# A change to a kernel

A Trainium2 kernel in Tile for eight cores. Each change is traced through the code before it is run; then its result is given, and at the end why.

## The inputs

From the reference program:

~~~python
D_MODEL = 1024
BATCH = 1
SEQ = 256
DEPTH = 2
HEAD_DIM = 64
N_BRANCH = 4
ROPE_THETA = 500000.0
PARTIAL_ROT = HEAD_DIM // 4
Q_BLOCK = 128
NORM_EPS = 1e-6
DSA_HEADS = 4
IDX_HEADS = 8
IDX_DIM = 32
IDX_ROT = IDX_DIM // 4
DSA_TOPK_MAX = 256
SB_HEADS = 4
MOBA_HEADS = 4
MOBA_BLOCK = 256
MOBA_TOPK = 3
MOBA_Q_BLOCK = 64
MLA_HEADS = 4
MLA_Q_RANK = 256
MLA_KV_RANK = 128
MLA_NOPE = 64
MLA_ROPE = 32
MLA_V = 64
BRANCH_WIDTH = 4 * HEAD_DIM
D_FF = 4 * D_MODEL
IN_WIDTHS = (
    DSA_HEADS * HEAD_DIM, DSA_HEADS * HEAD_DIM, DSA_HEADS * HEAD_DIM,
    IDX_HEADS * IDX_DIM, IDX_DIM, IDX_HEADS,
    SB_HEADS * HEAD_DIM, SB_HEADS * HEAD_DIM, SB_HEADS * HEAD_DIM,
    MOBA_HEADS * HEAD_DIM, MOBA_HEADS * HEAD_DIM, MOBA_HEADS * HEAD_DIM,
    MLA_Q_RANK, MLA_KV_RANK, MLA_ROPE,
    N_BRANCH * D_MODEL,
)
N_IN = sum(IN_WIDTHS)
kernel_name = 'hybrid_gated_sparse_sb_moba_mla'
_drawn_inputs = setup_float32
def setup_float32(seed: int = 0) -> dict:
    key = jax.random.key(0)
    ks = jax.random.split(key, 14)
    f32 = jnp.float32
    def nrm(k, shape, scale):
        return jax.random.normal(k, shape, f32) * scale
    return {
        'x': nrm(ks[0], (BATCH, SEQ, D_MODEL), 1.0),
        'norm_mix': 1.0 + nrm(ks[1], (DEPTH, D_MODEL), 0.05),
        'w_in': nrm(ks[2], (DEPTH, D_MODEL, N_IN), D_MODEL ** -0.5),
        'b_gate': nrm(ks[3], (DEPTH, N_BRANCH, D_MODEL), 0.1),
        'mla_q_norm': 1.0 + nrm(ks[4], (DEPTH, MLA_Q_RANK), 0.05),
        'mla_kv_norm': 1.0 + nrm(ks[5], (DEPTH, MLA_KV_RANK), 0.05),
        'w_uq': nrm(ks[6], (DEPTH, MLA_Q_RANK, MLA_HEADS * (MLA_NOPE + MLA_ROPE)), MLA_Q_RANK ** -0.5),
        'w_ukv': nrm(ks[7], (DEPTH, MLA_KV_RANK, MLA_HEADS * (MLA_NOPE + MLA_V)), MLA_KV_RANK ** -0.5),
        'w_branch': nrm(ks[8], (DEPTH, N_BRANCH, BRANCH_WIDTH, D_MODEL), BRANCH_WIDTH ** -0.5),
        'w_out': nrm(ks[9], (DEPTH, D_MODEL, D_MODEL), D_MODEL ** -0.5),
        'norm_mlp': 1.0 + nrm(ks[10], (DEPTH, D_MODEL), 0.05),
        'w_up': nrm(ks[11], (DEPTH, D_MODEL, D_FF), D_MODEL ** -0.5),
        'w_down': nrm(ks[12], (DEPTH, D_FF, D_MODEL), D_FF ** -0.5),
        'norm_final': 1.0 + nrm(ks[13], (D_MODEL,), 0.05),
    }
def setup_float32(seed=0):
    import zlib
    import numpy as np
    out = dict(_drawn_inputs(seed))
    spreads = {}
    factors = {'mla_q_norm': 8.0, 'mla_kv_norm': 4.388}
    for name, (base, spread) in spreads.items():
        noise = np.random.default_rng([zlib.crc32(name.encode()), seed]).standard_normal(out[name].shape)
        drawn = base * np.exp(spread * noise) if base else spread * noise
        out[name] = jnp.asarray(drawn.astype(out[name].dtype))
    for name, factor in factors.items():
        out[name] = (out[name] * factor).astype(out[name].dtype)
    return out
def setup_inputs():
    return {k: jnp.asarray(v).astype(jnp.bfloat16) for k, v in setup_float32(0).items()}
~~~

## The kernel

This version passes the check below. Parts that the changes do not touch are left out, as marked.

~~~python
import ml_dtypes
import numpy as np
import concourse.bass as bass
from concourse import mybir
F32 = mybir.dt.float32
F16 = mybir.dt.float16
I32 = mybir.dt.int32
BF = mybir.dt.bfloat16
ACT = mybir.ActivationFunctionType
ALU = mybir.AluOpType
AX = mybir.AxisListType
CORES = ("core_a", "core_b", "hbm")
GROUPS = [list(range(8))]
S, D = 256, 1024
EPS = 1e-6
NEG = -1e30
REPL = -3e38
def input_shard_spec():
    return {
        "w_branch": (None, None, None, CORES),
        "b_gate": (None, None, CORES),
        "w_out": (None, None, CORES),
        "w_up": (None, None, CORES),
        "w_down": (None, CORES, None),
    }
def _tables():
    pos = np.arange(S, dtype=np.float32)[:, None]
    def cs(n):
        inv = (1.0 / (np.float32(500000.0) ** (np.arange(0, n, 2, dtype=np.float32) / np.float32(n)))).astype(np.float32)
        ang = (pos * inv[None, :]).astype(np.float32)
        c, s = np.cos(ang), np.sin(ang)
        return np.concatenate([c, c, s, -s], axis=1)
    return np.concatenate([cs(16), cs(8), cs(32)], axis=1).astype(np.float32)
def _masks():
    s = np.arange(S)
    causal = np.where(s[None, :] <= s[:, None], 0.0, NEG)
    past = np.where(s[None, :] < s[:, None], 0.0, NEG)
    return np.stack([causal, past], axis=1).astype(ml_dtypes.bfloat16)
def kernel(tc, ins, outs):
# ... lines 40 to 51 left out
    BR = (2, 1, 3, 0)
    SYNC = mybir.DependencyInfo(mybir.DependencyClass.Sync, mybir.DependencyReason.DATA)
# ... lines 54 to 65 left out
    ):
        def ps(shape, dt=F32):
            return ppr.tile(shape, dt, name="ps", tag="ps")
        def ps_k():
            return ppk.tile([128, 512], F32, name="psw", tag="psw")
        def ps_q():
            return ppq.tile([128, 512], F32, name="psq", tag="psq")
        def ps_g():
            return ppg.tile([128, 2, 256], F32, name="psg", tag="psg")
        def ts(eng, out, in0, s1, s2=None, op0=ALU.mult, op1=ALU.bypass):
            if s2 is None:
                return eng.tensor_scalar(out=out, in0=in0, scalar1=s1, scalar2=None, op0=op0)
            return eng.tensor_scalar(out=out, in0=in0, scalar1=s1, scalar2=s2, op0=op0, op1=op1)
        def tt(eng, out, a, b, op=ALU.mult):
            return eng.tensor_tensor(out=out, in0=a, in1=b, op=op)
        W = []
        for l in range(2):
            W.append({
                "wa": wp.tile([128, 8, 1288], BF, name=f"wa{l}"),
                "uq": wp.tile([128, 2, 96], BF, name=f"uq{l}"),
                "ukv": wp.tile([128, 128], BF, name=f"ukv{l}"),
                "wg": wp.tile([128, 8, 4, 128], BF, name=f"wg{l}"),
                "wb": wp.tile([128, 2, 4, 128], BF, name=f"wb{l}"),
                "wo": wp.tile([128, 8, 128], BF, name=f"wo{l}"),
                "wu": wp.tile([128, 8, 512], BF, name=f"wu{l}"),
                "wd": wp.tile([128, 4, 1024], BF, name=f"wd{l}"),
            })
        def dma(o, i):
            return lambda: nc.sync.dma_start(out=o, in_=i)
        def issue(loads, after=None):
            for f in loads:
                d = f()
                if after is not None:
                    tc.add_manual_dep(d.ins, after.ins.name, SYNC, reason="load after")
        def attn_loads(l):
            w = W[l]
            wi = ins["w_in"][l].rearrange("(k p) c -> p k c", p=128)
            wa = w["wa"]
            def three(col, bases):
                return [
                    dma(wa[:, :, col + 64 * i:col + 64 * i + 64], wi[:, :, bass.ds(sh * 64 + base, 64)])
                    for i, base in enumerate(bases)
                ]
            return (
                [dma(wa[:, :, 0:296], wi[:, :, 768:1064])]
                + [dma(wa[:, 4 * i:4 * i + 4, 296:712], wi[:, 4 * i:4 * i + 4, 2600:3016]) for i in range(2)]
                + three(712, (256, 2088, 1320))
                + three(1096, (0, 1832, 1064))
                + [
                    dma(w["uq"][:], ins["w_uq"][l].rearrange("(k p) c -> p k c", p=128)[:, :, bass.ds(sh * 96, 96)]),
                    dma(w["ukv"][:], ins["w_ukv"][l][:, bass.ds(sh * 128, 128)]),
                ]
                + three(904, (512, 2344, 1576))
            )
        def gate_loads(l):
            wi = ins["w_in"][l].rearrange("(k p) c -> p k c", p=128)
            return [dma(W[l]["wg"][:, :, n, :], wi[:, :, bass.ds(scid + (3016 + 1024 * n), 128)]) for n in BR]
        def proj_loads(l):
            w = W[l]
            return [
                dma(w["wb"][64 * (b % 2):64 * (b % 2) + 64, b // 2, :, :],
                    ins["w_branch"][l][BR[b]].rearrange("(h p) c -> p h c", p=64))
                for b in range(4)
            ] + [dma(w["wo"][:], ins["w_out"][l].rearrange("(k p) c -> p k c", p=128))]
        def mlp_loads(l):
            w = W[l]
            wu = ins["w_up"][l].rearrange("(k p) c -> p k c", p=128)
            wd = ins["w_down"][l].rearrange("(k p) c -> p k c", p=128)
            return [dma(w["wu"][:, 2 * i:2 * i + 2, :], wu[:, 2 * i:2 * i + 2, :]) for i in range(4)] + [
                dma(w["wd"][:, i:i + 1, :], wd[:, i:i + 1, :]) for i in range(4)
            ]
        x_nat = sp.tile([128, 2, D], BF, name="x_nat", tag="big2")
        grow = cp.tile([48, 128], BF, name="grow")
        growm = cp.tile([16, 128], BF, name="growm")
        tabk = cp.tile([128, 2, 112], F32, name="tabk")
        tabq = cp.tile([128, 112], F32, name="tabq")
        maskb = cp.tile([128, 2, 256], BF, name="maskb")
        x_own = cp.tile([128, 2, 128], BF, name="x_own")
        A, G, P, M = attn_loads(0), gate_loads(0), proj_loads(0), mlp_loads(0)
# ... lines 145 to 149 left out
        onesf = cp.tile([128, 128], F32, name="onesf")
        nc.vector.memset(onesf[:], 1.0)
        act0 = cp.tile([128, 1], F32, name="act0")
# ... lines 153 to 165 left out
        issue(G[2:3])
        issue(P[0:4])
        issue(G[3:4])
        L1 = attn_loads(1)
        later = {
            "proj": P[4:] + M[0:4],
            "wo": M[4:7],
            "up": M[7:8] + L1[0:3],
            "part": L1[3:5],
            "xn0": L1[5:6],
            "xn1": L1[6:] + gate_loads(1) + proj_loads(1) + mlp_loads(1),
        }
        onesb = cp.tile([128, 512], BF, name="onesb")
        nc.vector.memset(onesb[:], 1.0)
        wide1 = cp.tile([128, 1152], BF, name="wide1")
        identf = cp.tile([128, 128], F32, name="identf")
# ... lines 182 to 186 left out
        mhalf = cp.tile([128, 3], F32, name="mhalf")
        nc.gpsimd.memset(mhalf[:], -0.5)
        zeros = cp.tile([128, 256], F32, name="zeros")
        nc.gpsimd.memset(zeros[:], 0.0)
        cum = cp.tile([128, 257], F32, name="cum")
        nc.gpsimd.memset(cum[:, 256:257], 1.0)
        ident16 = cp.tile([128, 128], F16, name="ident16")
        identb = cp.tile([128, 128], BF, name="identb")
        nc.vector.tensor_copy(out=identb[:], in_=identf[:])
        nc.vector.tensor_copy(out=ident16[:], in_=identf[:])
        maskC, maskS = maskb[:, 0, :], maskb[:, 1, :]
        def warm(n):
            pw = ps_g()
            for _ in range(n):
                nc.tensor.matmul(pw[:].rearrange("p a b -> p (a b)"), lhsT=onesb[:, 0:128], rhs=onesb[:], start=True, stop=True)
# ... lines 202 to 204 left out
        reg0 = cp.tile([128, 1], F32, name="reg0")
# ... lines 206 to 209 left out
        gmix = cp.tile([128, 16], F32, name="gmix")
        nc.vector.tensor_copy(out=gmix[:], in_=pgm)
        ss0 = cp.tile([128, 2], F32, name="ss0")
        xsq = sp.tile([128, D], BF, name="xsq")
        def square_x(t):
            nc.scalar.activation(out=xsq[:], in_=x_nat[:, t, :], func=ACT.Square, accum_out=ss0[:, t:t + 1])
        for t in range(2):
            square_x(t)
        h0 = mp.tile([128, 2, 8, 128], F16, name="xg_0")
# ... lines 219 to 227 left out
        gf = cp.tile([128, 48], F32, name="gf")
        bgh = cp.tile([128, 8], F32, name="bgh")
        gown = cp.tile([128, 4], F32, name="gown")
        ghalf = cp.tile([128, 2], F32, name="ghalf")
        gq = cp.tile([128, 4], F32, name="gq")
        def setup_gains():
            pgr = ps_q()[:, 0:24].bitcast(BF)
            nc.tensor.transpose(pgr[:, 0:38], grow[0:38, :], identb[0:38, 0:38])
            nc.vector.tensor_copy(out=gf[:, 0:38], in_=pgr[:, 0:38])
            ts(nc.vector, gq[:], gf[:, 32:36], 96.0 ** -0.5)
        def setup_gains_late():
            ts(nc.vector, bgh[:], gf[:, 24:32], 0.5)
            nc.vector.tensor_copy(out=gown[:, 0:1], in_=gf[:, bass.ds(vpid, 1)])
            nc.vector.tensor_copy(out=gown[:, 1:2], in_=gf[:, bass.ds(vpid + 8, 1)])
            nc.vector.tensor_copy(out=gown[:, 2:3], in_=gmix[:, bass.ds(vpid + 8, 1)])
            nc.vector.tensor_copy(out=gown[:, 3:4], in_=gf[:, bass.ds(vpid + 16, 1)])
            ts(nc.vector, ghalf[:], gown[:, 0:2], 0.5)
        def rsqrt(v, n, name):
            y = sp.tile([128, 3], F32, name=name)
            tt(nc.gpsimd, y[:, 0:n], v, mhalf[:, 0:n], ALU.pow)
            return y
        def rope_ops(dst, src, C, Sn, shape, n, name, eng=nc.vector):
            a = sp.tile([128] + shape + [2 * n], F32, name=name + "_a")
            b = sp.tile([128] + shape + [2 * n], F32, name=name + "_b")
            return [
                lambda: tt(eng, a[:], src, C),
                lambda: tt(eng, b[:], src, Sn),
                lambda: tt(eng, dst[..., 0:n], a[..., 0:n], b[..., n:2 * n], ALU.add),
                lambda: tt(eng, dst[..., n:2 * n], a[..., n:2 * n], b[..., 0:n], ALU.add),
            ]
        def run(*lists):
            for i in range(max(len(x) for x in lists)):
                for x in lists:
                    if i < len(x):
                        x[i]()
        def first(l, hT):
            wa = W[l]["wa"]
            f = {"p_ik": ps([128, 2, 32]), "p_ck": ps_g()[:, 0, :]}
            def ik(t):
                for k in range(8):
                    nc.tensor.matmul(
                        f["p_ik"][:, t, :], lhsT=hT[:, t, k, :], rhs=wa[:, k, 256:288], start=(k == 0), stop=(k == 7)
                    )
            def ck(t):
                for k in range(8):
                    nc.tensor.matmul(
                        f["p_ck"][:, 128 * t:128 * t + 128], lhsT=wa[:, k, 552:680], rhs=hT[:, t, k, :], start=(k == 0), stop=(k == 7)
                    )
            def ck_all(k0, k1):
                for k in range(k0, k1):
                    nc.tensor.matmul(
                        f["p_ck"].rearrange("p (h q) -> p h q", h=2), lhsT=wa[:, k, 552:680], rhs=hT[:, :, k, :],
                        start=(k == 0), stop=(k == 7)
                    )
            def key(t, k0=0, k1=8):
                if "pk" not in f:
                    f["pk"] = ps_k()[:, 0:448].rearrange("p (t c) -> p t c", t=2)
                for k in range(k0, k1):
                    nc.tensor.matmul(
                        f["pk"][:, t, :], lhsT=hT[:, t, k, :], rhs=wa[:, k, 680:904], start=(k == 0), stop=(k == 7)
                    )
            f.update(ik=ik, ck=ck, ck_all=ck_all, key=key)
            return f
        def layer(l, hT, xres, cc, sems, dst, ss, f):
# ... lines 292 to 294 left out
            def send(outt, src, i, **pat):
                inc = cc.remote_dma_broadcast_einops(outt, src, remote_sem=sems[i], **pat)
                cc.wait_inc(sems[i], inc, acquire=[outt])
            def hq(k):
                return hT[:].rearrange("p h k q -> p (h k q)")[:, k * 128:k * 128 + 1152][:, bass.ds(tr, 128)]
            def hall(k):
                return hT[:, :, k, :]
            def v2(ap):
                return ap.rearrange("p (h q) -> p h q", h=2)
# ... lines 304 to 307 left out
            ik16 = sp.tile([128, 2, 4, 32], F16, name="ik16")
            ra = sp.tile([128, 2, 8], F32, name="rik_a")
            rb_ = sp.tile([128, 2, 8], F32, name="rik_b")
# ... lines 311 to 317 left out
            vx = sp.tile([128, 3], F32, name="vx")
            if l == 0:
                ss3 = ss
            else:
                ss3 = sp.tile([128, 2], F32, name="ss3")
# ... lines 323 to 328 left out
            iq16 = sp.tile([128, 8, 32], F16, name="iq16")
# ... lines 330 to 334 left out
            iw = sp.tile([128, 8], F32, name="iw")
            nc.scalar.copy(out=iw[:], in_=p_q1[:, 288:296])
            run(riq[2:4])
            dgr = sp.tile([128, 2, 128], F16, name="dgr_rb")
            for t in range(2):
                ts(nc.vector, dgr[:, t, :], ident16[:], rs[:, t:t + 1])
            p_q2 = ps_q()
            def latent_q(j):
                for k in range(8):
                    nc.tensor.matmul(
                        p_q2[:, 128 * j:128 * j + 128], lhsT=wa[:, k, 296 + 128 * j:424 + 128 * j], rhs=hq(k), start=(k == 0), stop=(k == 7)
                    )
            if l == 1:
                f["ck"](1)
                latent_q(0)
            else:
                warm(2)
            iT = sp.tile([128, 4, 128], F16, name="iT")
# ... lines 353 to 362 left out
            dg = sp.tile([128, 8, 128], F16, name="dg")
            def diag(eng, *heads):
                for hh in heads:
                    ts(eng, dg[:, hh, :], ident16[:], iw[:, hh:hh + 1])
# ... lines 367 to 373 left out
            cT = sp.tile([128, 256], F32, name="cT")
            sqc = sp.tile([128, 4, 128], BF, name="sqc")
            cTs = sp.tile([128, 2, 256], BF, name="cTs")
            qTs = sp.tile([128, 2, 256], BF, name="qTs")
            def split(o, i):
                nc.gpsimd.tensor_copy(out=o[:, 0, :], in_=i)
                tt(nc.gpsimd, o[:, 1, :], i, o[:, 0, :], ALU.subtract)
            def latent_k():
                nc.scalar.mul(out=cT[:], in_=p_ck, mul=gf[:, 36 + l:37 + l])
                nc.scalar.activation(out=sqc[:, 0:2, :].rearrange("p a b -> p (a b)"), in_=p_ck, func=ACT.Square, scale=2.0 ** 0.5)
                split(cTs, cT[:])
            if l == 1:
                latent_k()
            rel = sp.tile([128, 8, 256], F16, name="rel", tag="big1")
# ... lines 388 to 416 left out
            tks = sp.tile([128, 2, 32], F32, name="tks")
            for t in range(2):
                ts(nc.vector, tks[:, t, :], tabk[:, t, 0:32], rs[:, t:t + 1])
            rq8 = sp.tile([128, 1], F32, name="rq8")
            ts(nc.vector, rq8[:], rs[:, 2:3], 0.125)
            tqs = sp.tile([128, 32], F32, name="tqs")
# ... lines 423 to 426 left out
            wk = sp.tile([128, 256], F32, name="wk")
            m8 = sp.tile([128, 8, 8], F32, name="m8")
            tks_ = []
            for i in range(8):
                src = p_sc if i == 0 else wk[:]
                tks_.append(lambda i=i, src=src: nc.vector.max(out=m8[:, i, :], in_=src))
                tks_.append(lambda i=i, src=src: nc.vector.match_replace(
                    out=wk[:], in_to_replace=m8[:, i, :], in_values=src, imm_value=REPL))
            def tk(*fill):
                tks_.pop(0)()
                for f in fill:
                    f()
# ... lines 439 to 443 left out
            vn = sp.tile([128, 3], F32, name="vn")
            st = sp.tile([128, 3], F32, name="st")
            nc.scalar.mul(out=st[:], in_=p_st[:, 0:3], mul=1.0 / 256)
            evx = sp.tile([128, 3], F32, name="evx")
# ... lines 448 to 450 left out
            qT = sp.tile([128, 2, 128], F32, name="qT")
# ... lines 452 to 460 left out
            kk16 = sp.tile([128, 2, 192], F16, name="kk16")
            krs = sp.tile([128, 2, 32], F32, name="krs")
            qq16 = sp.tile([128, 192], F16, name="qq16")
            def kview(ap):
                return ap.rearrange("p t (h c) -> p t h c", c=64)[:, :, :, 0:16]
            kvq = sp.tile([128, 3, 160], F32, name="kvq")
# ... lines 467 to 478 left out
            for t in range(2):
                nc.scalar.mul(out=kk16[:, t, :], in_=pk[:, t, 32:224], mul=rs[:, t:t + 1])
            tk(rq[0], rq[1])
            if l == 0:
                setup_gains_late()
            nc.scalar.mul(out=qq16[:], in_=p_q2[:, 256:448], mul=rq8[:, 0:1])
            tk(rk[2], rk[3], rq[2], rq[3])
            while len(tks_) > 2:
# ... lines 487 to 501 left out
            qrs = sp.tile([128, 32], F32, name="qrs")
# ... lines 503 to 507 left out
            vd16 = sp.tile([128, 2, 64], F16, name="vd16")
            nc.gpsimd.tensor_copy(out=vd16[:], in_=kvq[:, 0:2, 0:64])
            pgs = []
            p_v = ps_g()[:].rearrange("p a b -> p (a b)")[:, 0:384].rearrange("p (t c) -> p t c", t=2)
            def values(t, k0=0, k1=8):
                for k in range(k0, k1):
                    nc.tensor.matmul(
                        p_v[:, t, :], lhsT=hT[:, t, k, :], rhs=wa[:, k, 904:1096], start=(k == 0), stop=(k == 7)
                    )
            values(0)
            v16 = sp.tile([128, 2, 192], F16, name="v16")
            def value_copy(t):
                nc.scalar.mul(out=v16[:, t, :], in_=p_v[:, t, :], mul=rs[:, t:t + 1])
            value_copy(0)
            pb_ = ps_q()[:, 0:256]
            nc.tensor.matmul(pb_, lhsT=onesb[:, 0:128], rhs=dgr[:].rearrange("p a b -> p (a b)"), start=True, stop=True)
            pgs.append(ps_g())
            def gate_view(b):
                return pgs[b // 2][:, b % 2, :]
            gate_q = [(b, k) for b in range(4) for k in range(8)]
            def gate_mm(n):
                for _ in range(min(n, len(gate_q))):
                    b, k = gate_q.pop(0)
                    nc.tensor.matmul(v2(gate_view(b)), lhsT=wg[:, k, BR[b], :], rhs=hall(k), start=(k == 0), stop=(k == 7))
            p_d, p_o0 = ps_k()[:, 0:256], ps_k()[:, 0:128]
            nc.tensor.matmul(p_d, lhsT=identb[:], rhs=maskC, start=True, stop=False)
            gate_mm(4)
            ptk = ps([128, 6, 128], F16)
            for t in range(2):
                nc.tensor.transpose(ptk[:, t, :], kk16[:, t, 0:128], ident16[:])
# ... lines 538 to 541 left out
            kT = sp.tile([128, 6, 128], F16, name="kT")
# ... lines 543 to 549 left out
            p_m = ps([128, 256])
            nc.tensor.matmul(p_m[:], lhsT=kT[64:128, 2, :], rhs=kmT[64:128, :], start=True, stop=True)
            nc.tensor.matmul(p_d, lhsT=kT[0:64, 2, :], rhs=kmT[0:64, :], start=False, stop=True)
            p_s = ps([128, 256])
            nc.tensor.matmul(p_s[:], lhsT=identb[:], rhs=maskS, start=True, stop=False)
            nc.tensor.matmul(p_s[:], lhsT=kT[0:64, 5, :], rhs=ksT, start=False, stop=True)
            rT = sp.tile([96, 3, 128], F32, name="rT")
            nc.scalar.copy(out=rT[:], in_=ptr[:])
            rb = sp.tile([128, 256], F32, name="rb")
            nc.scalar.copy(out=rb[:], in_=pb_)
            es = sp.tile([128, 256], F32, name="es")
            nc.scalar.activation(out=es[:], in_=p_s[:], func=ACT.Tanh, scale=0.5)
            fail = sp.tile([128, 256], F32, name="fail")
# ... lines 563 to 567 left out
            values(1)
            p_o1 = ps_q()[:, 0:128]
            gates = sp.tile([128, 4, 256], F32, name="gates")
            def gate_in(b):
                tt(nc.vector, gates[:, b, :], gate_view(b), rb[:])
            def gate_out(b):
                n = BR[b]
                nc.scalar.activation(
                    out=gates[:, b, :], in_=gates[:, b, :], func=ACT.Tanh, scale=0.5, bias=bgh[:, 4 * l + n:4 * l + n + 1]
                )
            def row_max(p_l, mask, name):
                ld = sp.tile([128, 256], F32, name="ld" + name)
                nm = sp.tile([128, 1], F32, name="nm" + name)
                nc.vector.tensor_tensor_reduce(
                    out=ld[:], in0=p_l, in1=mask, scale=-1.0, scalar=3e38, op0=ALU.add, op1=ALU.min, accum_out=nm[:]
                )
                return ld, nm
            def exps(ld, nm, name):
                pe = sp.tile([128, 256], F16, name="pe" + name)
                rsum = sp.tile([128, 1], F32, name="rsum" + name)
                nc.scalar.activation(out=pe[:], in_=ld[:], func=ACT.Exp, bias=nm[:, 0:1], scale=-1.0, accum_out=rsum[:])
                return pe, rsum
            def normed(pe, rsum, name):
                ri = sp.tile([128, 1], F32, name="ri" + name)
                pn = sp.tile([128, 256], F16, name="pn" + name)
                return [
                    lambda: nc.vector.reciprocal(out=ri[:], in_=rsum[:]),
                    lambda: ts(nc.vector, pn[:], pe[:], ri[:, 0:1]),
                ], pn
            def p_trans(pn):
                ptp = ps([128, 2, 128], F16)
                for t in range(2):
                    nc.tensor.transpose(ptp[:, t, :], pn[:, t * 128:(t + 1) * 128], ident16[:])
                return ptp
            def p_copy(ptp, name, eng):
                pT = sp.tile([128, 2, 128], F16, name="pT" + name)
                (nc.scalar.copy if eng is nc.scalar else eng.tensor_copy)(out=pT[:], in_=ptp[:])
                return pT
            def pv(pT, v, dst_ps, base):
                for t in range(2):
                    nc.tensor.matmul(dst_ps[base:base + 64, :], lhsT=v(t), rhs=pT[:, t, :], start=(t == 0), stop=(t == 1))
            maskD = sp.tile([128, 256], BF, name="maskD")
            def mask_topk():
                ts(nc.vector, maskD[:], wk[:], -2e38, NEG, ALU.is_gt, ALU.mult)
            if l == 0:
                tk()
                tk()
                mask_topk()
            ld_m = row_max(p_m[:], maskC, "m")
            pe_m, rsum_m = exps(*ld_m, "m")
            sb_m, pn_m = normed(pe_m, rsum_m, "m")
            if l == 1:
                tk()
                tk()
                mask_topk()
            pe_d, rsum_d = exps(*row_max(p_d, maskD[:], "d"), "d")
            pe_l, rsum_l = exps(*row_max(p_l[:], maskC, "l"), "l")
            sb_l, pn_l = normed(pe_l, rsum_l, "l")
            run(sb_m)
            gate_mm(4)
            pt_m = p_trans(pn_m)
            pt_d = p_trans(pe_d)
# ... lines 630 to 632 left out
            asb = sp.tile([128, 256], F16, name="asb")
            tt(nc.vector, asb[:], cum[:, 1:257], cum[:, 0:256], ALU.subtract)
            pT_m = p_copy(pt_m, "m", nc.scalar)
            value_copy(1)
            pgs.append(ps_g())
            run(sb_l)
            gate_mm(4)
            pt_s = p_trans(asb)
            pt_l = p_trans(pn_l)
            pT_d = p_copy(pt_d, "d", nc.vector)
            pT_s = p_copy(pt_s, "s", nc.scalar)
            ri_d = sp.tile([128, 1], F32, name="rid")
            nc.vector.reciprocal(out=ri_d[:], in_=rsum_d[:])
            dgi = sp.tile([128, 128], F16, name="dgi")
            ts(nc.vector, dgi[:], ident16[:], ri_d[:, 0:1])
            oT = [sp.tile([128, 128], F16, name=f"oT{i}") for i in range(2)]
            og = [dst["og0"], dst["og1"]]
            pv(pT_m, lambda t: v16[:, t, 64:128], p_o0, 0)
            p_o2 = ps_k()[:, 0:128]
            pv(pT_d, lambda t: v16[:, t, 0:64], p_o2, 64)
            pv(pT_s, lambda t: v16[:, t, 128:192], p_o0, 64)
            p_ri = ps([128, 128])
            nc.tensor.matmul(p_ri[64:128, :], lhsT=onesb[:, 0:64], rhs=dgi[:], start=True, stop=True)
            pT_l = p_copy(pt_l, "l", nc.scalar)
            nc.scalar.copy(out=oT[0][:], in_=p_o0)
            send(og[0][:], oT[0][:], 0, repeat="R p f -> S p R f")
            pv(pT_l, lambda t: vd16[:, t, :], p_o1, 0)
            rirow = sp.tile([128, 128], F32, name="rirow")
            nc.scalar.copy(out=rirow[64:128, :], in_=p_ri[64:128, :])
            nc.scalar.copy(out=oT[1][0:64, :], in_=p_o1[0:64, :])
            o1 = tt(nc.vector, oT[1][64:128, :], p_o2[64:128, :], rirow[64:128, :])
            if l == 0:
                issue(later["proj"], o1)
            send(og[1][:], oT[1][:], 1, repeat="R p f -> S p R f")
            gate_mm(12)
            def proj(b, p_p):
                ogv = og[b // 2][:].rearrange("p (r h) q -> p h r q", h=4)
                for hh in range(4):
                    for i in range(2):
                        nc.tensor.matmul(
                            v2(p_p[i]), lhsT=w["wb"][64 * i:64 * i + 64, b // 2, hh, :],
                            rhs=ogv[64 * i:64 * i + 64, hh, :, :], start=(hh == 0), stop=(hh == 3)
                        )
            prs = [sp.tile([128, 256], F16, name=f"prod{b}") for b in range(4)]
            def gated(b, p_p, c0=0, c1=256):
                nc.vector.scalar_tensor_tensor(
                    out=prs[b][:, c0:c1], in0=gates[:, b, c0:c1], scalar=1.0, in1=p_p[:, c0:c1], op0=ALU.add, op1=ALU.mult
                )
# ... lines 681 to 683 left out
            gate_mm(8)
            gate_in(0)
            gate_out(0)
            gate_in(1)
            gate_out(1)
            p_p += [ps_k()[:, 0:256] for _ in range(2)]
            proj(2, p_p[2:])
            gate_in(2)
            gate_out(2)
# ... lines 693 to 695 left out
            gate_in(3)
            gate_out(3)
# ... lines 698 to 704 left out
            mrg = sp.tile([128, 2, 128], F16, name="mrg")
            mg = dst["mg"]
            for h, (c0, c1) in enumerate(halves):
                gated(3, p_p[3], c0, c1)
                tt(nc.vector, mrg[:, h, :], prs[3][:, c0:c1], prs[0][:, c0:c1], ALU.add)
                send(mg[:, h], mrg[:, h, :], 2 + h, repeat="R p f -> S p R f")
            xpre = sp.tile([128, 256], F32, name="xpre")
            ts(nc.vector, xpre[:], xres[:], gown[:, l:l + 1])
            warm(11)
            x2h = sp.tile([128, 2, 128], F16, name="x2h")
# ... lines 715 to 718 left out
                    mm = nc.tensor.matmul(p_x[h][:], lhsT=w["wo"][:, k, :], rhs=mg[:, h, k, :], start=(k == 0), stop=(k == 7))
# ... lines 720 to 725 left out
            x2 = mp.tile([128, 256], F32, name="x2")
# ... lines 727 to 730 left out
            def ss_square(xf, name):
                sqo = sp.tile([128, 256], BF, name="sqo" + name)
                n = xf.shape[1]
                nc.scalar.activation(out=sqo[:, 0:n], in_=xf, func=ACT.Square)
                return sqo[:, 0:n], n // 128
            def ss_send(sq, outt, i, name):
                sqo, n = sq
                pss = ps([128, 2])
                for t in range(n):
                    nc.tensor.matmul(
                        pss[:, t:t + 1], lhsT=sqo[:, t * 128:(t + 1) * 128], rhs=onesb[:, 0:1], start=True, stop=True
                    )
                ssl = sp.tile([128, 2], F32, name="ssl" + name)
                c = nc.scalar.copy(out=ssl[:, 0:n], in_=pss[:, 0:n])
                if l == 0 and name in ("2", "n1"):
                    issue(later["up" if name == "2" else "xn1"], c)
                send(outt, ssl[:, 0:n], i, repeat="R p f -> S p R f")
# ... lines 748 to 751 left out
            x2T = sp.tile([128, 256], F32, name="x2T")
            nc.scalar.copy(out=x2T[:], in_=px2[:])
            uT = sp.tile([128, 2, 4, 128], BF, name="uT")
            pus = [[ps_g()[:, 0, 0:128] for _ in range(2)] + [ps_k()[:, 0:128] for _ in range(2)]]
            def up(h):
                for m in range(4):
# ... lines 758 to 764 left out
                    ur = sp.tile([128, 128], BF, name=f"ur{m % 2}")
# ... lines 766 to 769 left out
            ssr = sp.tile([128, 2], F32, name="ssr")
            r2 = sp.tile([128, 2], F32, name="r2")
            dgs = sp.tile([128, 2, 128], F32, name="dgs")
            dgr2 = sp.tile([128, 2, 128], F32, name="dgr2")
            dgr2s = sp.tile([128, 2, 256], BF, name="dgr2s")
            def scales():
                nc.vector.tensor_reduce(out=ssr[:], in_=dst["ss2"][:].rearrange("p r t -> p t r"), axis=AX.X, op=ALU.add)
                ts(nc.vector, ssr[:], ssr[:], 1.0 / D, EPS, ALU.mult, ALU.add)
                nc.vector.reciprocal(out=r2[:], in_=ssr[:])
                for t in range(2):
                    ts(nc.vector, dgr2[:, t, :], identf[:], r2[:, t:t + 1])
                split(dgr2s, dgr2[:].rearrange("p a b -> p (a b)"))
                for t in range(2):
                    ts(nc.gpsimd, dgs[:, t, :], identf[:], ssr[:, t:t + 1])
# ... lines 784 to 786 left out
            part = sp.tile([128, 2, 8, 128], BF, name="part", tag="big1")
            def down(p_, h, m):
                for k in range(4):
                    nc.tensor.matmul(
                        p_, lhsT=w["wd"][:, k, m * 128:(m + 1) * 128], rhs=uT[:, h, k, :], start=(k == 0), stop=(k == 3)
                    )
            def pair(pd, h, j):
                for i in range(2):
                    down(pd[:, 128 * i:128 * i + 128], h, 2 * j + i)
                o, i = part[:, h, 2 * j:2 * j + 2, :], pd.rearrange("p (a b) -> p a b", a=2)
                if j % 2 == 0:
                    return nc.scalar.copy(out=o, in_=i)
                return nc.vector.tensor_copy(out=o, in_=i)
# ... lines 800 to 810 left out
            r2row = sp.tile([128, 256], F32, name="r2row")
            nc.scalar.copy(out=r2row[:], in_=p_r2)
            r2g = sp.tile([128, 256], F32, name="r2g")
# ... lines 814 to 822 left out
            xr = mp.tile([128, 256], F32, name=f"xres_{(l + 1) % 2}")
            xh = sp.tile([128, 2, 128], F16, name="xh")
            xt = sp.tile([128, 2, 128], F16, name="xt")
            g = None if last else first(1, xn)
            def part_sum(h):
                c0, c1 = halves[h]
                p_s2 = ps([128, 128])
                nc.tensor.matmul(p_s2[:], lhsT=x2T[:, c0:c1], rhs=dgs[:, h, :], start=True, stop=False)
                for k in range(8):
                    nc.tensor.matmul(p_s2[:], lhsT=identb[:], rhs=pg[:, h, k, :], start=False, stop=(k == 7))
                return p_s2
            def residual(h, p_s2):
                c0, c1 = halves[h]
                def scaled():
                    return tt(nc.vector, xh[:, h, :], p_s2[:], r2g[:, c0:c1])
                if not last:
                    d = scaled()
                    send(xn[:, h], xh[:, h, :], 9 + h, repeat="R p f -> S p R f")
                    if h == 0:
                        issue(later["xn0"], d)
                tt(nc.vector, xr[:, c0:c1], p_s2[:], r2row[:, c0:c1])
                if last:
                    scaled()
                return ss_square(xr[:, c0:c1], f"n{h}")
            def send_last(h):
                pxt = ps([128, 128], F16)
                nc.tensor.transpose(pxt[:], xh[:, h, :], ident16[:])
                nc.vector.tensor_copy(out=xt[:, h, :], in_=pxt[:])
                send(xn[:, h], xt[:, h, :], 9 + h, repeat="R p f -> S p R f")
            sq = residual(0, part_sum(0))
            if last:
# ... lines 854 to 856 left out
                sq = residual(1, part_sum(1))
                ss_send(sq, dst["ssn"][:, 1], 12, "n1")
                send_last(1)
            else:
# ... lines 861 to 866 left out
                g["key"](0, 0, 3)
                ss_send(sq, dst["ssn"][:, 1], 12, "n1")
                g["key"](0, 3, 8)
            return xn, xr, g
        xres = mp.tile([128, 256], F32, name="xres_0")
        hT, ss = h0, ss0
        f = first(0, h0)
        for l in range(2):
            dst = {
                "og0": mp.tile([128, 8, 128], F16, name="og0"),
                "og1": mp.tile([128, 8, 128], F16, name="og1"),
                "mg": mp.tile([128, 2, 8, 128], F16, name="mg"),
                "x2g": mp.tile([128, 2, 8, 128], F16, name="x2g"),
                "pg": mp.tile([128, 2, 8, 128], BF, name="pg"),
                "xn": mp.tile([128, 2, 8, 128], F16, name=f"xg_{(l + 1) % 2}"),
                "ss2": mp.tile([128, 8, 2], F32, name="ss2"),
                "ssn": mp.tile([128, 2, 8, 1], F32, name=f"ssn{l}"),
# ... lines 884 to 887 left out
        for t in range(2):
            ss3 = sp.tile([128, 1], F32, name=f"ss3_{t}")
            nc.vector.tensor_reduce(out=ss3[:], in_=ss[:, t, :, 0], axis=AX.X, op=ALU.add)
            vx = sp.tile([128, 1], F32, name=f"vx_{t}")
            ts(nc.gpsimd, vx[:], ss3[:], 1.0 / D, EPS, ALU.mult, ALU.add)
            rs = rsqrt(vx[:], 1, f"rs_{t}")
            y = sp.tile([128, 8, 128], BF, name=f"y{t}", tag=f"y{t}")
            nc.scalar.mul(out=y[:, 0:2, :], in_=hT[:, t, 0:2, :], mul=rs[:, 0:1])
            ts(nc.vector, y[:, 2:8, :], hT[:, t, 2:8, :], rs[:, 0:1])
# ... lines 897 to 900 left out
~~~

## The check

Each version is built for the chip and then run in the instruction-level simulator with its race detector on. The run must end, and the outputs must be finite and agree with the reference within bounds. A version can fail by a data race, a semaphore race, a deadlock, NaN or inf, wrong values, a read of memory that it has not written, or a refusal by the build. The simulator fills memory that was never written with NaN and refuses most reads of bytes that still belong to an earlier tile. Tile gives a tile its slot at its first write; tiles of one tag take their slots in the order in which the code first writes them, while other ready work may be reordered; a deadlock over slots is found when the kernel is built.

## Change 1, to the kernel above

~~~diff
--- before.py
+++ after.py
@@ -126,7 +126,10 @@
                 dma(w["wb"][64 * (b % 2):64 * (b % 2) + 64, b // 2, :, :],
                     ins["w_branch"][l][BR[b]].rearrange("(h p) c -> p h c", p=64))
                 for b in range(4)
-            ] + [dma(w["wo"][:], ins["w_out"][l].rearrange("(k p) c -> p k c", p=128))]
+            ] + [
+                dma(w["wo"][:, 4 * i:4 * i + 4, :], ins["w_out"][l].rearrange("(k p) c -> p k c", p=128)[:, 4 * i:4 * i + 4, :])
+                for i in range(2)
+            ]
         def mlp_loads(l):
             w = W[l]
             wu = ins["w_up"][l].rearrange("(k p) c -> p k c", p=128)
@@ -163,17 +166,19 @@
         nc.sync.dma_start(
             out=x_own[:], in_=ins["x"][0].rearrange("(t p) d -> p t d", p=128)[:, :, bass.ds(scid, 128)]
         )
-        issue(G[2:3])
-        issue(P[0:4])
-        issue(G[3:4])
-        L1 = attn_loads(1)
+        issue(G[2:])
+        issue(P[0:5])
+        L1, M1 = attn_loads(1), mlp_loads(1)
         later = {
-            "proj": P[4:] + M[0:4],
-            "wo": M[4:7],
-            "up": M[7:8] + L1[0:3],
-            "part": L1[3:5],
+            "proj": P[5:] + M[0:4],
+            "mrg": M[4:5],
+            "wo": M[5:7],
+            "up": M[7:8] + L1[0:4],
+            "part": L1[4:5],
             "xn0": L1[5:6],
-            "xn1": L1[6:] + gate_loads(1) + proj_loads(1) + mlp_loads(1),
+            "xnb": L1[6:7],
+            "xn1": L1[7:] + gate_loads(1) + proj_loads(1) + M1[0:4],
+            "proj1": M1[4:],
         }
         onesb = cp.tile([128, 512], BF, name="onesb")
         nc.vector.memset(onesb[:], 1.0)
@@ -235,8 +240,8 @@
             nc.tensor.transpose(pgr[:, 0:38], grow[0:38, :], identb[0:38, 0:38])
             nc.vector.tensor_copy(out=gf[:, 0:38], in_=pgr[:, 0:38])
             ts(nc.vector, gq[:], gf[:, 32:36], 96.0 ** -0.5)
+            ts(nc.gpsimd, bgh[:], gf[:, 24:32], 0.5)
         def setup_gains_late():
-            ts(nc.vector, bgh[:], gf[:, 24:32], 0.5)
             nc.vector.tensor_copy(out=gown[:, 0:1], in_=gf[:, bass.ds(vpid, 1)])
             nc.vector.tensor_copy(out=gown[:, 1:2], in_=gf[:, bass.ds(vpid + 8, 1)])
             nc.vector.tensor_copy(out=gown[:, 2:3], in_=gmix[:, bass.ds(vpid + 8, 1)])
@@ -346,7 +351,6 @@
                     )
             if l == 1:
                 f["ck"](1)
-                latent_q(0)
             else:
                 warm(2)
             iT = sp.tile([128, 4, 128], F16, name="iT")
@@ -360,6 +364,8 @@
                 nc.tensor.matmul(
                     ptik[:, t, :], lhsT=ik16[:, t, :, :].rearrange("p a b -> p (a b)"), rhs=dgr[:, t, :], start=True, stop=True
                 )
+            if l == 1:
+                latent_q(0)
             dg = sp.tile([128, 8, 128], F16, name="dg")
             def diag(eng, *heads):
                 for hh in heads:
@@ -479,10 +485,9 @@
             for t in range(2):
                 nc.scalar.mul(out=kk16[:, t, :], in_=pk[:, t, 32:224], mul=rs[:, t:t + 1])
             tk(rq[0], rq[1])
-            if l == 0:
-                setup_gains_late()
             nc.scalar.mul(out=qq16[:], in_=p_q2[:, 256:448], mul=rq8[:, 0:1])
-            tk(rk[2], rk[3], rq[2], rq[3])
+            tk(rk[2], rk[3])
+            tk(rq[2], rq[3])
             while len(tks_) > 2:
                 tk()
             run(rope_ops(kq[:, 0:2, 64:96], krs[:], tabk[:, :, 48:80], tabk[:, :, 80:112], [2], 16, "rkr", nc.gpsimd))
@@ -515,13 +520,15 @@
                         p_v[:, t, :], lhsT=hT[:, t, k, :], rhs=wa[:, k, 904:1096], start=(k == 0), stop=(k == 7)
                     )
             values(0)
+            values(1)
             v16 = sp.tile([128, 2, 192], F16, name="v16")
             def value_copy(t):
                 nc.scalar.mul(out=v16[:, t, :], in_=p_v[:, t, :], mul=rs[:, t:t + 1])
             value_copy(0)
+            value_copy(1)
             pb_ = ps_q()[:, 0:256]
             nc.tensor.matmul(pb_, lhsT=onesb[:, 0:128], rhs=dgr[:].rearrange("p a b -> p (a b)"), start=True, stop=True)
-            pgs.append(ps_g())
+            pgs += [ps_g(), ps_g()]
             def gate_view(b):
                 return pgs[b // 2][:, b % 2, :]
             gate_q = [(b, k) for b in range(4) for k in range(8)]
@@ -531,7 +538,6 @@
                     nc.tensor.matmul(v2(gate_view(b)), lhsT=wg[:, k, BR[b], :], rhs=hall(k), start=(k == 0), stop=(k == 7))
             p_d, p_o0 = ps_k()[:, 0:256], ps_k()[:, 0:128]
             nc.tensor.matmul(p_d, lhsT=identb[:], rhs=maskC, start=True, stop=False)
-            gate_mm(4)
             ptk = ps([128, 6, 128], F16)
             for t in range(2):
                 nc.tensor.transpose(ptk[:, t, :], kk16[:, t, 0:128], ident16[:])
@@ -547,16 +553,16 @@
             ptr = ps([96, 3, 128])
             for t in (0, 1, 2):
                 nc.tensor.transpose(ptr[:, t, :], kq[:, t, :], identf[:])
+            gate_mm(2)
             p_m = ps([128, 256])
             nc.tensor.matmul(p_m[:], lhsT=kT[64:128, 2, :], rhs=kmT[64:128, :], start=True, stop=True)
             nc.tensor.matmul(p_d, lhsT=kT[0:64, 2, :], rhs=kmT[0:64, :], start=False, stop=True)
             p_s = ps([128, 256])
             nc.tensor.matmul(p_s[:], lhsT=identb[:], rhs=maskS, start=True, stop=False)
             nc.tensor.matmul(p_s[:], lhsT=kT[0:64, 5, :], rhs=ksT, start=False, stop=True)
+            gate_mm(3)
             rT = sp.tile([96, 3, 128], F32, name="rT")
             nc.scalar.copy(out=rT[:], in_=ptr[:])
-            rb = sp.tile([128, 256], F32, name="rb")
-            nc.scalar.copy(out=rb[:], in_=pb_)
             es = sp.tile([128, 256], F32, name="es")
             nc.scalar.activation(out=es[:], in_=p_s[:], func=ACT.Tanh, scale=0.5)
             fail = sp.tile([128, 256], F32, name="fail")
@@ -565,7 +571,8 @@
             nc.tensor.matmul(
                 p_l[:], lhsT=rT[:, 2, :], rhs=rT[:, 0:2, :].rearrange("p a b -> p (a b)"), start=True, stop=True
             )
-            values(1)
+            rb = sp.tile([128, 256], F32, name="rb")
+            nc.scalar.copy(out=rb[:], in_=pb_)
             p_o1 = ps_q()[:, 0:128]
             gates = sp.tile([128, 4, 256], F32, name="gates")
             def gate_in(b):
@@ -587,21 +594,17 @@
                 rsum = sp.tile([128, 1], F32, name="rsum" + name)
                 nc.scalar.activation(out=pe[:], in_=ld[:], func=ACT.Exp, bias=nm[:, 0:1], scale=-1.0, accum_out=rsum[:])
                 return pe, rsum
-            def normed(pe, rsum, name):
-                ri = sp.tile([128, 1], F32, name="ri" + name)
-                pn = sp.tile([128, 256], F16, name="pn" + name)
-                return [
-                    lambda: nc.vector.reciprocal(out=ri[:], in_=rsum[:]),
-                    lambda: ts(nc.vector, pn[:], pe[:], ri[:, 0:1]),
-                ], pn
-            def p_trans(pn):
-                ptp = ps([128, 2, 128], F16)
+            def over(out, i, rsum):
+                nc.gpsimd.tensor_scalar(out=out, in0=i, scalar1=rsum[:, 0:1], scalar2=None, op0=ALU.divide)
+            def p_trans(pn, ptp=None):
+                if ptp is None:
+                    ptp = ps([128, 2, 128], F16)[:]
                 for t in range(2):
                     nc.tensor.transpose(ptp[:, t, :], pn[:, t * 128:(t + 1) * 128], ident16[:])
                 return ptp
             def p_copy(ptp, name, eng):
                 pT = sp.tile([128, 2, 128], F16, name="pT" + name)
-                (nc.scalar.copy if eng is nc.scalar else eng.tensor_copy)(out=pT[:], in_=ptp[:])
+                (nc.scalar.copy if eng is nc.scalar else eng.tensor_copy)(out=pT[:], in_=ptp)
                 return pT
             def pv(pT, v, dst_ps, base):
                 for t in range(2):
@@ -609,62 +612,52 @@
             maskD = sp.tile([128, 256], BF, name="maskD")
             def mask_topk():
                 ts(nc.vector, maskD[:], wk[:], -2e38, NEG, ALU.is_gt, ALU.mult)
-            if l == 0:
-                tk()
-                tk()
-                mask_topk()
+            tk()
+            tk()
             ld_m = row_max(p_m[:], maskC, "m")
-            pe_m, rsum_m = exps(*ld_m, "m")
-            sb_m, pn_m = normed(pe_m, rsum_m, "m")
-            if l == 1:
-                tk()
-                tk()
-                mask_topk()
-            pe_d, rsum_d = exps(*row_max(p_d, maskD[:], "d"), "d")
-            pe_l, rsum_l = exps(*row_max(p_l[:], maskC, "l"), "l")
-            sb_l, pn_l = normed(pe_l, rsum_l, "l")
-            run(sb_m)
-            gate_mm(4)
-            pt_m = p_trans(pn_m)
-            pt_d = p_trans(pe_d)
+            mask_topk()
+            ld_d = row_max(p_d, maskD[:], "d")
+            ld_l = row_max(p_l[:], maskC, "l")
             nc.vector.tensor_tensor_scan(
                 out=cum[:, 0:256][:, ::-1], data0=fail[:, ::-1], data1=zeros[:], initial=1.0, op0=ALU.mult, op1=ALU.max
             )
             asb = sp.tile([128, 256], F16, name="asb")
             tt(nc.vector, asb[:], cum[:, 1:257], cum[:, 0:256], ALU.subtract)
+            pe_m, rsum_m = exps(*ld_m, "m")
+            pe_d, rsum_d = exps(*ld_d, "d")
+            pe_l, rsum_l = exps(*ld_l, "l")
+            pn_m = sp.tile([128, 256], F16, name="pnm")
+            over(pn_m[:], pe_m[:], rsum_m)
+            dgi = sp.tile([128, 2, 128], F16, name="dgi")
+            over(dgi[:, 1, :], ident16[:], rsum_d)
+            over(dgi[:, 0, :], ident16[:], rsum_l)
+            gate_mm(8)
+            pt_d = p_trans(pe_d)
+            pt_m = p_trans(pn_m)
+            pT_d = p_copy(pt_d, "d", nc.vector)
             pT_m = p_copy(pt_m, "m", nc.scalar)
-            value_copy(1)
-            pgs.append(ps_g())
-            run(sb_l)
-            gate_mm(4)
-            pt_s = p_trans(asb)
-            pt_l = p_trans(pn_l)
-            pT_d = p_copy(pt_d, "d", nc.vector)
+            gate_mm(2)
+            pt_l = p_trans(pe_l)
+            pT_l = p_copy(pt_l, "l", nc.scalar)
+            pt_s = p_trans(asb, ps_k()[:, 0:128].bitcast(F16).rearrange("p (t q) -> p t q", t=2))
             pT_s = p_copy(pt_s, "s", nc.scalar)
-            ri_d = sp.tile([128, 1], F32, name="rid")
-            nc.vector.reciprocal(out=ri_d[:], in_=rsum_d[:])
-            dgi = sp.tile([128, 128], F16, name="dgi")
-            ts(nc.vector, dgi[:], ident16[:], ri_d[:, 0:1])
             oT = [sp.tile([128, 128], F16, name=f"oT{i}") for i in range(2)]
             og = [dst["og0"], dst["og1"]]
             pv(pT_m, lambda t: v16[:, t, 64:128], p_o0, 0)
-            p_o2 = ps_k()[:, 0:128]
-            pv(pT_d, lambda t: v16[:, t, 0:64], p_o2, 64)
+            pv(pT_d, lambda t: v16[:, t, 0:64], p_o1, 64)
+            p_ri = ps([128, 128])
+            for i in (1, 0):
+                nc.tensor.matmul(p_ri[64 * i:64 * i + 64, :], lhsT=onesb[:, 0:64], rhs=dgi[:, i, :], start=True, stop=True)
+            pv(pT_l, lambda t: vd16[:, t, :], p_o1, 0)
             pv(pT_s, lambda t: v16[:, t, 128:192], p_o0, 64)
-            p_ri = ps([128, 128])
-            nc.tensor.matmul(p_ri[64:128, :], lhsT=onesb[:, 0:64], rhs=dgi[:], start=True, stop=True)
-            pT_l = p_copy(pt_l, "l", nc.scalar)
+            rirow = sp.tile([128, 128], F32, name="rirow")
+            nc.scalar.copy(out=rirow[:], in_=p_ri[:])
             nc.scalar.copy(out=oT[0][:], in_=p_o0)
             send(og[0][:], oT[0][:], 0, repeat="R p f -> S p R f")
-            pv(pT_l, lambda t: vd16[:, t, :], p_o1, 0)
-            rirow = sp.tile([128, 128], F32, name="rirow")
-            nc.scalar.copy(out=rirow[64:128, :], in_=p_ri[64:128, :])
-            nc.scalar.copy(out=oT[1][0:64, :], in_=p_o1[0:64, :])
-            o1 = tt(nc.vector, oT[1][64:128, :], p_o2[64:128, :], rirow[64:128, :])
-            if l == 0:
-                issue(later["proj"], o1)
+            o1 = tt(nc.vector, oT[1][:], p_o1, rirow[:])
+            issue(later["proj1" if last else "proj"], o1)
             send(og[1][:], oT[1][:], 1, repeat="R p f -> S p R f")
-            gate_mm(12)
+            gate_mm(24)
             def proj(b, p_p):
                 ogv = og[b // 2][:].rearrange("p (r h) q -> p h r q", h=4)
                 for hh in range(4):
@@ -681,20 +674,14 @@
             halves = ((0, 128), (128, 256))
             p_p = [ps([128, 256])[:] for _ in range(2)]
             proj(0, p_p)
-            gate_mm(8)
-            gate_in(0)
-            gate_out(0)
-            gate_in(1)
-            gate_out(1)
+            for b in range(4):
+                gate_in(b)
+                gate_out(b)
             p_p += [ps_k()[:, 0:256] for _ in range(2)]
             proj(2, p_p[2:])
-            gate_in(2)
-            gate_out(2)
             gated(0, p_p[0])
             gated(1, p_p[1])
             tt(nc.vector, prs[0][:], prs[0][:], prs[1][:], ALU.add)
-            gate_in(3)
-            gate_out(3)
             gated(2, p_p[2])
             tt(nc.vector, prs[0][:], prs[0][:], prs[2][:], ALU.add)
             if l == 0:
@@ -706,8 +693,12 @@
             mg = dst["mg"]
             for h, (c0, c1) in enumerate(halves):
                 gated(3, p_p[3], c0, c1)
-                tt(nc.vector, mrg[:, h, :], prs[3][:, c0:c1], prs[0][:, c0:c1], ALU.add)
+                d = tt(nc.vector, mrg[:, h, :], prs[3][:, c0:c1], prs[0][:, c0:c1], ALU.add)
+                if l == 0 and h == 1:
+                    issue(later["mrg"], d)
                 send(mg[:, h], mrg[:, h, :], 2 + h, repeat="R p f -> S p R f")
+            if l == 0:
+                setup_gains_late()
             xpre = sp.tile([128, 256], F32, name="xpre")
             ts(nc.vector, xpre[:], xres[:], gown[:, l:l + 1])
             warm(11)
@@ -838,8 +829,7 @@
                 if not last:
                     d = scaled()
                     send(xn[:, h], xh[:, h, :], 9 + h, repeat="R p f -> S p R f")
-                    if h == 0:
-                        issue(later["xn0"], d)
+                    issue(later["xn0" if h == 0 else "xnb"], d)
                 tt(nc.vector, xr[:, c0:c1], p_s2[:], r2row[:, c0:c1])
                 if last:
                     scaled()
@@ -854,6 +844,7 @@
                 ss_send(sq, dst["ssn"][:, 0], 11, "n0")
                 send_last(0)
                 warm(2)
+                r3.append(final_scale(dst["ssn"], 0))
                 sq = residual(1, part_sum(1))
                 ss_send(sq, dst["ssn"][:, 1], 12, "n1")
                 send_last(1)
@@ -864,10 +855,16 @@
                 sq = residual(1, p_s2)
                 g["ik"](0)
                 g["ck"](0)
-                g["key"](0, 0, 3)
                 ss_send(sq, dst["ssn"][:, 1], 12, "n1")
-                g["key"](0, 3, 8)
+                g["key"](0)
             return xn, xr, g
+        r3 = []
+        def final_scale(ssn, t):
+            ss3 = sp.tile([128, 1], F32, name=f"ss3_{t}")
+            nc.vector.tensor_reduce(out=ss3[:], in_=ssn[:, t, :, 0], axis=AX.X, op=ALU.add)
+            v3 = sp.tile([128, 1], F32, name=f"vx_{t}")
+            ts(nc.gpsimd, v3[:], ss3[:], 1.0 / D, EPS, ALU.mult, ALU.add)
+            return rsqrt(v3[:], 1, f"rs_{t}")
         xres = mp.tile([128, 256], F32, name="xres_0")
         hT, ss = h0, ss0
         f = first(0, h0)
@@ -885,15 +882,11 @@
             with tc.collective(replica_groups=GROUPS, shared_outs=[t[:] for t in dst.values()], sems=13) as cc:
                 hT, xres, f = layer(l, hT, xres, cc, cc.sems, dst, ss, f)
                 ss = dst["ssn"]
+        r3.append(final_scale(ss, 1))
         for t in range(2):
-            ss3 = sp.tile([128, 1], F32, name=f"ss3_{t}")
-            nc.vector.tensor_reduce(out=ss3[:], in_=ss[:, t, :, 0], axis=AX.X, op=ALU.add)
-            vx = sp.tile([128, 1], F32, name=f"vx_{t}")
-            ts(nc.gpsimd, vx[:], ss3[:], 1.0 / D, EPS, ALU.mult, ALU.add)
-            rs = rsqrt(vx[:], 1, f"rs_{t}")
             y = sp.tile([128, 8, 128], BF, name=f"y{t}", tag=f"y{t}")
-            nc.scalar.mul(out=y[:, 0:2, :], in_=hT[:, t, 0:2, :], mul=rs[:, 0:1])
-            ts(nc.vector, y[:, 2:8, :], hT[:, t, 2:8, :], rs[:, 0:1])
+            nc.scalar.mul(out=y[:, 0:2, :], in_=hT[:, t, 0:2, :], mul=r3[t][:, 0:1])
+            ts(nc.vector, y[:, 2:8, :], hT[:, t, 2:8, :], r3[t][:, 0:1])
             nc.sync.dma_start(
                 out=out[0].rearrange("(t p) d -> t p d", p=128)[t], in_=y[:].rearrange("p a b -> p (a b)")
             )
~~~

### Trace

1. Hunks in order.
 - `proj_loads`: the `wo` load becomes two, by k rows 0:4 and 4:8; the list grows from 5 to 6.
 - Load schedule: `later` gains `mrg`, `xnb`, `proj1`; slices of P, M, L1, M1 move.
 - `bgh` goes to `setup_gains`, on gpsimd.
 - `latent_q(0)` for l=1 moves behind the `ptik` matmuls (`psq` tile `p_q2`).
 - `setup_gains_late` moves from the top-k phase to just before `xpre`; one `tk` splits into two.
 - `values(1)` and `value_copy(1)` come early; both gate tiles (`psg`) are requested at once; gate counts change; the `rb` copy moves.
 - `normed` is replaced by `over` (gpsimd divide). `pt_s` moves to `ps_k`, `pT_d`'s product to `p_o1[64:128]`; `p_o2` goes. `dgi` becomes [128,2,128], and `rirow` covers all partitions.
 - Gate inputs, residual loads, `key(0)` and the final scale (`r3`) are reordered.

2. Loads for layer 0. Is any piece dropped, or read before it is written? P has 6 entries: `issue(P[0:5])` takes four `wb` pieces and `wo` rows 0:4; `P[5:]` in `proj` has rows 4:8. M has 8: `M[0:4]` (all of `wu`) in `proj`, 4 in `mrg`, 5:7 in `wo`, 7 in `up`. The `wo` and `part` issues are on lines left out, but those keys remain. `mrg` is issued in the merge loop at h=1, well before `down` is called. All pieces are covered.

3. Loads for layer 1. L1 has 1+2+3+3+2+3 = 14 entries. They split as 0:4, 4:5, 5:6, 6:7 and 7:. `key` reads columns 680:904; 680:712 come with entries 1 and 2, 712:904 with 3, 4, 5. Entry 5 is issued in `residual(0)`, and `g["key"](0)` now comes after `residual(1)` and `ss_send`. Entry 6 (columns 1096:1160) goes with `xnb` and is not in the columns that `first` reads. `M1[0:4]` is `wu`, in `xn1`; `M1[4:]` is `wd`, issued at `issue(later["proj1" if last else "proj"], o1)` in layer 1 before `down`. Each printed dependency's source (`d`, `o1`, `c`) is created before its loads, so the added waits point backwards in the code. `last` must be bound by then; its definition is on a line left out.

4. `bgh`. Its source `gf[:, 24:32]` is written two lines above inside `setup_gains`, columns 0:38. Gpsimd reads SBUF only, which the Trainium skill's GPSIMD page requires. The reader, `gate_out`, comes much later.

5. `setup_gains_late`. Who reads `gown` or `ghalf` between the old and new places? Printed readers begin with `ts(nc.vector, xpre[:], xres[:], gown[:, l:l + 1])`, directly behind the new call. Columns 0 to 3 hold layer gains for the MLP norm, next mix norm and final norm, which belong to the part behind `xpre`. Lines 698 to 704 are left out and could hold a reader; nothing printed points to one.

6. `tks_`: 16 closures. The split pops one more before `while len(tks_) > 2`, and two pops remain before `mask_topk`. It fails only if the old loop ran zero times with exactly 2 left. Some pops are left out; the presence of the loop suggests a margin. The final pop is the i=7 `match_replace`, still ahead of `mask_topk` and `row_max(p_d, maskD[:], "d")`.

7. `latent_q(0)`. Could the later first write of `p_q2` upset the `psq` order? For l=0 no call stands at the old place, so that layer already writes `p_q2` further on; layer 1 now moves the same way. Its weights, columns 296:424, came with entries 1 and 2.

8. `psg`. `p_v` holds t=0 at 192 fp32 and t=1 at 192, 1536 bytes, one bank. `values(1)`'s start clears written-bits of the bank, not data, and group 0 is finished, so `value_copy(0)` still reads its sums; the engines are kept apart by the tile's dependencies. Printed gate calls: 2+3+8+2 = 15, then 24, where `min(n, len(gate_q))` caps the rest at 17. Number 0 is (0,0); number 8 starts b=1 in `pgs[0]` after b=0 has stopped; number 14 is (1,6); number 16 is the first write of `pgs[1]`. By then both value copies have released `p_v`. Should omitted lines call `gate_mm` too, both tiles already exist in the list. `warm(11)` follows the gate reads. Closed by `value_copy(1)` directly behind `value_copy(0)`.

9. `psw`. First writes: `p_d`, then `pt_s` in `p_trans(asb, ...)`, then `p_o0` in `pv(pT_m, ..., p_o0, 0)`. With two slots, `p_o0` waits for `p_d`'s release by `row_max`, which PE does not feed further after `p_d`'s stop. The next two, `p_p[2:]`, wait for the scalar copies to `pT_s` and `oT[0]`. `pt_s` is emptied before that. No wait points forwards. Its shape: 128 fp32 = 256 fp16 = (2,128); each transpose writes 128 contiguous fp16 from a 4-byte boundary, which keeps every pair in an aligned word as the PSUM page of the Trainium skill asks.

10. `ps`. After `p_m`, `p_s`, `p_l` come `pt_d`, `pt_m`, `pt_l`, `p_ri`. Suppose only two slots: `pt_d` needs `es` to have read `p_s`, and `pt_m` needs `row_max(p_l)`. Vector runs the three maxima and the scan before any copy out of `pt_d`, and none of these need `pt_d`. Scalar's three `exps` need only those maxima; `over` needs only `pe_m` and the sums. `pt_l` waits for `pT_d`, already queued. No cycle.

11. `p_o1` and `psq`. `rb` reads `pb_` before `p_o1`'s first write. `pT_d` writes partitions 64:128, `pT_l` 0:64: separate quadrants, so each start clears only its own bits. The same holds for the two halves of `p_ri` and of `p_o0`.

12. Arithmetic. `over(dgi[:, 1, :], ident16[:], rsum_d)` gives diag(1/sum_d); ones times it puts 1/sum_d[q] on rows 64:128, matching `pT_d`. Index 0 takes `rsum_l`, matching unnormalised `pe_l` on rows 0:64. `tt(nc.vector, oT[1][:], p_o1, rirow[:])` has one PSUM input, as the PSUM page allows. All of `rirow` is written by `p_ri[:]`, itself fully written by both matmuls. The `exps` values stay within fp16, at most 1, and each row sum is at least about 1. Is divide accepted on gpsimd with an fp16 input and an fp32 scalar? The Trainium skill does not say; all operands are SBUF.

13. Gate tail. `rb` precedes `gate_in`; all 32 gate matmuls are issued before the first. `gated(3)` still follows `gate_out(3)`.

14. `final_scale`. It reads `ssn[:, 0]` within the collective. `ss_send(sq, dst["ssn"][:, 0], 11, "n0")` ran before, and `wait_inc(..., acquire=[outt])` covers that slice, as `scales` relies on for `ss2`. Can Vector waiting there stop a peer? Each core sends its n0 sums and first `xn` half before its own reduce, so no core needs another's later work. `r3` and `final_scale` are bound before `layer` is called. `r3[0]` comes from layer 1, `r3[1]` after the loop; the unique names `rs_0` and `rs_1` keep both alive.

15. SBUF: `dgi` gains 256 bytes, while `pnl`, `ril`, `rim` and `rid` go; no growth.

16. Weighing: no fault follows from the printed lines. The riskiest new accesses are `p_o1` shared by two heads, closed by its separate quadrants, and the early read of `ssn[:, 0]`, closed by the acquire in `send`. Remaining doubt is the left-out binding of `last`, the hidden pops, and the gpsimd divide. The forecast is that it passes.

Verdict before the run: it passes the check (chance of passing: 85 in 100).

### Result

The version was refused by the build.

~~~text
AssertionError: tensor_scalar on nc.gpsimd: op0=divide and op1=bypass must each be one of bypass, add, subtract, mult, max, min, is_equal, is_gt, is_ge, is_le, is_lt, the Pool engine's TENSOR_SCALAR op set (neuron-cc: NCC_IXCG966 "Instruction engine check failed (Pool)"; a bit-vector op pair is a Vector-engine-only form there, NCC_IBIR766). not_equal and the bit-vector ops run on nc.vector.tensor_scalar; divide, pow, mod and abs_max on neither engine's tensor_scalar
~~~

## Trying a fix

The build refuses `tensor_scalar on nc.gpsimd` because its `op0=divide` is outside the Pool op set the message lists; `op1=bypass` is in that set. The added helper `over` sets it off with `op0=ALU.divide`, and all three normalisations use it: `pn_m` and both halves of `dgi`. Step 12 asked about this divide, but the trace still forecast a pass. The message also bars divide from the Vector engine's `tensor_scalar`, so swapping engines is no cure. A repair has to supply 1/sum and then multiply, and `mult` is listed. `nc.vector.reciprocal` formed that value in the removed `normed`, so one call in `exps` serves all three uses. The other printed `tensor_scalar` calls on gpsimd use mult, alone or with add; the `pow` in `rsqrt` is a `tensor_tensor`.

~~~diff
--- before.py
+++ after.py
@@ -594,7 +594,9 @@
                 rsum = sp.tile([128, 1], F32, name="rsum" + name)
                 nc.scalar.activation(out=pe[:], in_=ld[:], func=ACT.Exp, bias=nm[:, 0:1], scale=-1.0, accum_out=rsum[:])
-                return pe, rsum
-            def over(out, i, rsum):
-                nc.gpsimd.tensor_scalar(out=out, in0=i, scalar1=rsum[:, 0:1], scalar2=None, op0=ALU.divide)
+                ri = sp.tile([128, 1], F32, name="ri" + name)
+                nc.vector.reciprocal(out=ri[:], in_=rsum[:])
+                return pe, ri
+            def over(out, i, ri):
+                ts(nc.gpsimd, out, i, ri[:, 0:1])
             def p_trans(pn, ptp=None):
                 if ptp is None:
~~~

Each `over` now multiplies by an fp32 column on gpsimd, the form `dgs` already uses. The reciprocals stand after the scan and `asb` in the code and need only the Scalar sums, so no wait runs in a circle. Three small tiles replace the earlier `rim`, `ril` and `rid`. The larger risk is a second fault that the refusal hid: the rearranged PSUM slots, the left-out binding of `last`, or hidden top-k pops. A pass remains likelier. Chance of passing: 80 in 100.

The patched version passed the check.

The run confirms that the build accepts the reciprocal and multiply in place of the divide, and that the whole change then passes; the patched version was not run on a chip. The patch cures the fault. It gives up the single Pool instruction per quotient: three reciprocals return to Vector. No hunk of the change was tested alone.

## Why change 1 failed

Whether an engine accepts an ALU op depends on the instruction as well as the engine. The assertion is raised while the kernel is built, before anything runs. Before the change the quotient never needed that op: `normed` and the old `dgi` lines paired `nc.vector.reciprocal` with a `ts` whose default op is `ALU.mult`.

On a chip. The build refuses this version, so no program exists and nothing reaches a chip.

The trace in hindsight. Step 12 reached the exact place: it asked "Is divide accepted on gpsimd with an fp16 input and an fp32 scalar?" and ended with "all operands are SBUF". Memory legality was allowed to stand in for op legality, and step 16 carried the divide only as a remaining doubt beside a pass at 85.

The printed code gave a warning, though not the list itself. The removed `normed` formed the quotient with a reciprocal and a multiply. `ALU.pow` in `rsqrt`, on gpsimd, goes through `tt`, a `tensor_tensor`, so it is no precedent for `tensor_scalar`. No printed `tensor_scalar` of the version before the change uses `divide`. A form with no precedent deserved far more weight.

The false conclusion is step 16's forecast that the version passes. The two accesses which that step called riskiest, the shared `p_o1` and the early read of `ssn[:, 0]`, are unchanged in the patched version, which passed.

To carry over. When a change introduces an ALU op in a `tensor_scalar`, or moves one to another engine, check that op against the op set of that engine and that instruction; an op accepted in `tensor_tensor`, or operands that all lie in SBUF, does not settle it.
